# Two-layer hybrid SSD and pooling diffusion transformer with gated FFN

A Trainium2 kernel in Tile, and a series of changes to it. Each change is traced through the code, then its result is given.

Each of two layers runs a pooling path, a grouped bidirectional SSD scan, an output merge and a gated FFN over 512 latent columns; the 256 context columns pass through all of layer 0 and feed the scan of layer 1. `run` walks weight items: every product is three matmuls on hi/lo float32r halves (`mm3`), accumulated in a `pl` or `pc` PSUM bank and evacuated by the item's `ev`. Side work such as `ssd_gen`, `dt_gen` and `adaln` consists of Python generators, each advanced one step when `mm3` has added up `SLOT` units of matmul time and calls `tick`. `manual_schedule` fixes PE to program order; on the other engines, order comes from tracked tile dependencies, from tag slots and, around the table preload in `fin`, from `keep_in_program_order` and `issue_after`. PSUM holds one pool, `ps`, whose tags share eight banks.

## The inputs

The reference program's inputs, by name, type and shape:

~~~text
x: float32 [1, 512, 1024]
c: float32 [1, 1024]
ctx: float32 [1, 256, 1024]
c_ctx: float32 [1024]
w_ada: float32 [2, 1024, 6144]
b_ada: float32 [2, 6144]
g_mix: float32 [2, 1024]
w_in: float32 [2, 1024, 9280]
conv_w: float32 [2, 5, 4096]
conv_b: float32 [2, 4096]
dt_bias: float32 [2, 2, 32]
a_log: float32 [2, 2, 32]
d_skip: float32 [2, 2, 32]
ssd_norm_w: float32 [2, 2048]
w_ssd_out: float32 [2, 2048, 1024]
pool_w: float32 [2, 4, 256, 256]
pool_scale: float32 [2, 1024]
w_pool_out: float32 [2, 1024, 1024]
w_out: float32 [2, 1024, 1024]
g_ffn: float32 [2, 1024]
w_gate_up: float32 [2, 1024, 5632]
w_down: float32 [2, 2816, 1024]
g_final: float32 [1024]
~~~

## The kernel

This version passes the check below.

~~~python
from contextlib import ExitStack
import numpy as np
import concourse.bass as bass
import concourse.tile as tile
from concourse import mybir
from concourse._compat import with_exitstack
F32 = mybir.dt.float32
F32R = mybir.dt.float32r
AF = mybir.ActivationFunctionType
ALU = mybir.AluOpType
PSUM = bass.MemoryType.PSUM
DRAM = bass.MemoryType.DRAM
P = 128
LAT, CTX = 512, 256
W = LAT + CTX
KT = 8
CO = 514
CW = CO + CTX
GROUPS = 8
EPS = 1e-6
HID = 2816
HT = HID // P
FPARTS = ((0, 8), (8, 8), (16, 6))
C_GMIX, C_GFFN, C_CW, C_CB, C_D0, C_D1 = 0, 8, 16, 176, 208, 224
C_SW, C_PS, C_BADA, C_DTB, C_ALOG, C_GFIN = 240, 256, 264, 312, 313, 377
NPK = 385
M_ID, M_LE, M_GE, M_GT, M_LT, M_ONE, M_MEAN, M_GMEAN = (i * P for i in range(8))
LOG1P = (0.999999999271439, -0.4999998172448636, 0.33332569182057536, -0.2498739275057332,
         0.19891537473050444, -0.16108631911400692, 0.12425102890284874, -0.0825353315392931,
         0.04155762209256862, -0.01344483078864869, 0.0020376904634758827)
SLOT = 2600.0
class _W:
    def __init__(self, k, src, n, lo):
        self.k, self.src, self.n, self.lo, self.t = k, src, n, lo, None
    def get(self):
        if self.t is None:
            self.t = self.k.load_w(self.src, self.n, self.lo)
        return self.t
class _K:
    def __init__(self, ctx, tc):
        self.tc, self.nc = tc, tc.nc
        self.uid = 0
        self.side, self.t = [], 0.0
        self.cst = ctx.enter_context(self.pool("cst", 1))
        self.wp = ctx.enter_context(self.pool("wp", 2))
        self.ps = ctx.enter_context(tc.tile_pool(name="ps", bufs=1, space=PSUM))
        self.dr = ctx.enter_context(tc.tile_pool(name="dr", bufs=1, space=DRAM))
    def pool(self, name, bufs, side="left"):
        return self.tc.tile_pool(name=name, bufs=bufs, side=side, reuse_waits="tile")
    def nm(self, s):
        self.uid += 1
        return f"{s}_{self.uid}"
    def tile(self, pool, tag, bufs, shape, dt=F32):
        return pool.tile(shape, dt, tag=tag, bufs=bufs, name=self.nm(tag))
    def psum(self, tag):
        return self.ps.tile([P, 512], F32, tag=tag, bufs={"pl": 2, "py": 2}.get(tag, 1), name=self.nm(tag))
    def dscr(self, name, shape):
        return self.dr.tile(shape, F32, tag=name, name=name)
    def load_w(self, src, n, lo_eng):
        nc = self.nc
        raw = self.tile(self.wp, "raw", 3, [P, 1024])
        nc.sync.dma_start(raw[:, :n], src)
        hi = self.tile(self.wp, "whi", 2, [P, 1024], F32R)
        lo = self.tile(self.wp, "wlo", 2, [P, 1024], F32R)
        with self.tc.high_priority():
            nc.scalar.copy(hi[:, :n], raw[:, :n])
            e = nc.vector if lo_eng == "V" else nc.gpsimd
            e.tensor_tensor(lo[:, :n], raw[:, :n], hi[:, :n].bitcast(F32), op=ALU.subtract)
        return hi, lo
    def W(self, src, n=1024, lo="V"):
        return _W(self, src, n, lo)
    def tick(self):
        self.t = 0.0
        for g in list(self.side):
            if next(g, StopIteration) is StopIteration:
                self.side.remove(g)
    def drain(self):
        while self.side:
            self.tick()
    def mm3(self, o, w, off, act, c0, c1, first, last, m=P):
        T = self.nc.tensor
        hi, lo = w.get()
        wh, wl = hi[:, off:off + m], lo[:, off:off + m]
        ah, al = act
        T.matmul(o, wh, ah[:, c0:c1], start=first, stop=False)
        T.matmul(o, wl, ah[:, c0:c1], start=False, stop=False)
        T.matmul(o, wh, al[:, c0:c1], start=False, stop=last)
        self.t += 3 * (c1 - c0) / 2.37
        if self.t >= SLOT:
            self.tick()
    def run(self, items, nxt=None):
        for i, it in enumerate(items):
            it["w"].get()
            n = items[i + 1]["w"] if i + 1 < len(items) else nxt
            if n is not None:
                n.get()
            acts, m = it["acts"], it.get("m", P)
            offs = it.get("offs") or [k * m for k in range(len(acts))]
            for c0, c1 in it["rg"]:
                if c0 >= LAT:
                    o = self.psum("pc")[:m, :c1 - c0]
                else:
                    o = self.psum("pl")[:m, :c1 - c0]
                for k, a in enumerate(acts):
                    self.mm3(o, it["w"], offs[k], a, c0, c1, k == 0, k == len(acts) - 1, m)
                it["ev"](o, c0, c1)
FULL = ((0, LAT), (LAT, W))
LATR = ((0, LAT),)
CTXR = ((LAT, W),)
HALVES = (((0, 256),), ((256, 512),))
@with_exitstack
def tile_hybrid_ssd_pool_dit(ctx, tc, xin, cond, wada, pk, win, wdt, wso, wpw, wpo, wo, wgu, wdn,
                             masks, rcount, out):
    nc = tc.nc
    V, A, G, T = nc.vector, nc.scalar, nc.gpsimd, nc.tensor
    K = _K(ctx, tc)
    ctx.enter_context(tc.manual_schedule(engines={mybir.EngineType.PE}))
    cst = K.cst
    mk = cst.tile([P, 8 * P], F32, name="mk")
    nc.sync.dma_start(mk[:], masks)
    ident = mk[:, M_ID:M_ID + P]
    epst = cst.tile([P, 1], F32, name="epst")
    V.memset(epst[:], EPS)
    cnd = cst.tile([P, KT, 2], F32, name="cnd")
    nc.sync.dma_start(cnd[:], cond)
    scnd = cst.tile([P, KT, 32], F32, name="scnd")
    V.memset(scnd[:], 0.0)
    A.activation(scnd[:, :, 0:2], cnd[:], AF.Silu)
    pks, mods, dsk, aneg = [], [], [], []
    for l in range(2):
        t = cst.tile([P, NPK], F32, name=f"pk{l}")
        nc.sync.dma_start(t[:], pk[l])
        pks.append(t)
        mods.append(cst.tile([P, 6, KT, 2], F32, name=f"mod{l}"))
        d = cst.tile([P, 16], F32, name=f"dsk{l}")
        G.tensor_tensor(d[:], t[:, C_D0:C_D0 + 16], t[:, C_D1:C_D1 + 16], op=ALU.add)
        dsk.append(d)
        a = cst.tile([P, 64], F32, name=f"aneg{l}")
        A.activation(a[:], t[:, C_ALOG:C_ALOG + 64], AF.Exp)
        G.tensor_scalar(a[:], a[:], -1.0, 0.0, op0=ALU.mult, op1=ALU.add)
        aneg.append(a)
    scaled = {1: C_GMIX, 4: C_GFFN}
    def adaln_section(l, s, pool, bufs):
        acc = K.psum("py")[:, :256]
        for k in range(KT):
            for hf in range(2):
                w = K.tile(pool, "wada", bufs, [P, 512])
                c0 = s * 1024 + hf * 512
                nc.sync.dma_start(w[:], wada[l, k * P:(k + 1) * P, c0:c0 + 512])
                for q in range(2):
                    j = 2 * hf + q
                    T.matmul(acc[32 * j:32 * j + 32, :], scnd[:, k, :], w[:, q * 256:(q + 1) * 256],
                             start=k == 0, stop=k == KT - 1, tile_position=(0, 32 * j), skip_group_check=True)
                yield
        row = K.tile(pool, "adarow", 1, [P, 256])
        V.tensor_copy(row[:], acc)
        yield
        tp = K.psum("py")
        for h in range(2):
            T.transpose(tp[:, h * P:(h + 1) * P], row[:, h * P:(h + 1) * P], ident)
        m = mods[l][:, s]
        b = pks[l][:, C_BADA + s * KT:C_BADA + (s + 1) * KT]
        for h in range(2):
            V.tensor_tensor(m[:, h::2, :],
                            tp[:, h * P:(h + 1) * P].rearrange("p (j c) -> p j c", c=32)[:, :, 0:2],
                            b[:, h::2].unsqueeze(2).to_broadcast([P, 4, 2]), op=ALU.add)
        if s in scaled:
            g = pks[l][:, scaled[s]:scaled[s] + KT].unsqueeze(2).to_broadcast([P, KT, 2])
            V.scalar_tensor_tensor(m, m, 1.0, g, op0=ALU.add, op1=ALU.mult)
        yield
    def adaln(secs, pool, bufs):
        for l, s in secs:
            yield from adaln_section(l, s, pool, bufs)
    class Rms:
        def __init__(self, pool, c0, c1, eng=V):
            self.pool, self.c0, self.c1, self.acc, self.eng = pool, c0, c1, None, eng
            self.r = None
        def add(self, t):
            c0, c1 = self.c0, self.c1
            q = K.tile(self.pool, "tmp", 4, [P, W])
            A.activation(q[:, c0:c1], t[:, c0:c1], AF.Square)
            if self.acc is None:
                self.acc = q
            else:
                self.eng.tensor_tensor(self.acc[:, c0:c1], self.acc[:, c0:c1], q[:, c0:c1], op=ALU.add)
        def fin(self, mask, early=False):
            c0, c1 = self.c0, self.c1
            r = K.tile(self.pool, "tmp", 4, [P, W])
            self.r = r
            for a in range(c0, c1, 512):
                b = min(c1, a + 512)
                o = K.psum("pcb")[:, :b - a]
                T.matmul(o, mk[:, mask:mask + P], self.acc[:, a:b], start=True, stop=True)
                ld = A.preload_act_table_set("natural_log_exp_and_others")
                tc.keep_in_program_order(ld)
                with tc.issue_after(ld.ins):
                    A.activation(r[:, a:b], o, AF.Ln, bias=epst[:])
                A.activation(r[:, a:b], r[:, a:b], AF.Exp, scale=-0.5)
                yield
    def norm_apply(rms, xt, acts, l, s, j):
        c0, c1 = rms.c0, rms.c1
        if rms.r is None:
            for _ in rms.fin(M_MEAN):
                pass
        r = rms.r
        for k in range(KT):
            t = K.tile(rms.pool, "tmp", 4, [P, W])
            hi, lo = acts[k]
            sh = mods[l][:, s, k, j:j + 1]
            V.scalar_tensor_tensor(t[:, c0:c1], xt[k][:, c0:c1], mods[l][:, s + 1, k, j:j + 1], r[:, c0:c1],
                                   op0=ALU.mult, op1=ALU.mult)
            A.activation(hi[:, c0:c1], t[:, c0:c1], AF.Identity, bias=sh)
            V.scalar_tensor_tensor(lo[:, c0:c1], t[:, c0:c1], sh, hi[:, c0:c1].bitcast(F32),
                                   op0=ALU.add, op1=ALU.subtract)
    def norm_gen(rms, *a):
        yield
        norm_apply(rms, *a)
    def pairs(pool, n=KT):
        return [(K.tile(pool, "h", 16, [P, W], F32R), K.tile(pool, "h", 16, [P, W], F32R)) for _ in range(n)]
    def split(t, hi, lo, n):
        A.copy(hi[:, :n], t[:, :n])
        V.tensor_tensor(lo[:, :n], t[:, :n], hi[:, :n].bitcast(F32), op=ALU.subtract)
    def pool_path(l, acts, cx, dp, first, nxt):
        n = W if cx else LAT
        rg = FULL if cx else LATR
        mdram, D = [], {}
        with K.pool(f"pp{l}", 2) as pp:
            if cx:
                K.side.append(adaln([(0, 2), (0, 4), (0, 3), (0, 5)], pp, 3))
            us = []
            for i in range(2):
                u = pp.tile([P, 912], F32, tag="pu", name=K.nm("pu"))
                ul = u[:, :640].rearrange("p (r w) -> p r w", w=80)
                G.memset(ul[:, :, 0:8], 0.0)
                G.memset(ul[:, :, 72:80], 0.0)
                G.memset(u[:, 640:648], 0.0)
                G.memset(u[:, 904:912], 0.0)
                us.append((u, ul))
            rcs, pms, qs, ths = {}, {}, {}, {}
            def u_item(i):
                gi = i // 2
                u, ul = us[i % 2]
                def ev(o, c0, c1):
                    if c0 == 0:
                        A.copy(ul[:, :, 8:72], o.rearrange("p (r w) -> p r w", w=64))
                    else:
                        A.copy(u[:, 648:904], o)
                    if c1 == n:
                        fin()
                def fin():
                    if gi not in rcs:
                        rcs[gi] = K.tile(pp, "rc", 2, [P, W])
                        nc.sync.dma_start(rcs[gi][:, :n], rcount[gi:gi + 1, :n].to_broadcast([P, n]))
                    rc = rcs[gi]
                    s = K.tile(pp, "sw", 2, [P, 912])
                    e = 912 if cx else 640
                    V.tensor_tensor(s[:, :e - 1], u[:, :e - 1], u[:, 1:e], op=ALU.add)
                    ln = e - 1
                    for st in range(1, gi + 1):
                        sh = 1 << st
                        ln -= sh
                        G.tensor_tensor(s[:, :ln], s[:, :ln], s[:, sh:sh + ln], op=ALU.add)
                    pm = K.tile(pp, "pm", 2, [P, W])
                    o = 8 - (1 << gi)
                    r3 = lambda t: t[:, :LAT].rearrange("p (r w) -> p r w", w=64)
                    V.tensor_tensor(r3(pm), s[:, :640].rearrange("p (r w) -> p r w", w=80)[:, :, o:o + 64], r3(rc),
                                    op=ALU.mult)
                    V.tensor_tensor(r3(pm), r3(pm), ul[:, :, 8:72], op=ALU.subtract)
                    if cx:
                        V.tensor_tensor(pm[:, LAT:], s[:, 640 + o:640 + o + CTX], rc[:, LAT:], op=ALU.mult)
                        V.tensor_tensor(pm[:, LAT:], pm[:, LAT:], u[:, 648:904], op=ALU.subtract)
                    pms[i] = (K.tile(pp, "pq", 20, [P, W], F32R), K.tile(pp, "pq", 20, [P, W], F32R))
                    split(pm, *pms[i], n)
                return dict(w=first if i == 0 and first else K.W(win[l, 48 + i]), acts=acts, rg=rg, ev=ev)
            pww = {}
            def pw_item(gi, ct):
                r = gi // 2
                if r not in pww:
                    pww[r] = K.W(wpw[l, r])
                base = ((gi % 2) * 2 + ct) * 256
                qi = 2 * gi + ct
                def ev(o, c0, c1):
                    if c0 == 0:
                        qs[qi] = (K.tile(pp, "pq", 20, [P, W], F32R), K.tile(pp, "pq", 20, [P, W], F32R),
                                  K.tile(pp, "pm", 2, [P, W]))
                    hi, lo, t = qs[qi]
                    A.activation(t[:, c0:c1], o, AF.Copy, scale=pks[l][:, C_PS + qi:C_PS + qi + 1])
                    if c1 == n:
                        split(t, hi, lo, n)
                return dict(w=pww[r], acts=[pms[2 * gi], pms[2 * gi + 1]], offs=[base, base + P], rg=rg, ev=ev)
            def gp_item(c):
                def ev(o, c0, c1):
                    if c0 == 0:
                        ths[c] = K.tile(pp, "th", 3, [P, W])
                    A.activation(ths[c][:, c0:c1], o, AF.Tanh, scale=0.5)
                return dict(w=K.W(win[l, 64 + c]), acts=acts, rg=rg, ev=ev)
            def po_item(c):
                def ev(o, c0, c1):
                    th = ths[c]
                    V.scalar_tensor_tensor(th[:, c0:c1], th[:, c0:c1], 1.0, o, op0=ALU.add, op1=ALU.mult)
                    if c1 == n:
                        d = K.dscr(f"m{c}", [P, W])
                        nc.sync.dma_start(d[:, :n], th[:, :n])
                        mdram.append(d)
                return dict(w=K.W(wpo[l, c]), acts=[qs[k][:2] for k in range(KT)], rg=rg, ev=ev)
            def dt_item():
                def ev(o, c0, c1):
                    if c0 == 0:
                        D["tp"] = tc.tile_pool(name=f"dtmp{l}", bufs=1, reuse_waits="tile")
                        D["tpp"] = D["tp"].__enter__()
                        D["raw"] = D["tpp"].tile([64, W], F32, name=K.nm("dtraw"))
                    A.activation(D["raw"][:, c0:c1], o, AF.Identity, bias=pks[l][:64, C_DTB:C_DTB + 1])
                return dict(w=K.W(wdt[l], 512), acts=acts, m=64, rg=FULL, ev=ev)
            gp = [gp_item(c) for c in range(KT)]
            K.run([u_item(i) for i in range(8)] + [dt_item()], gp[0]["w"])
            K.side.append(dt_gen(l, D, dp))
            pw = lambda gi: [pw_item(gi, 0), pw_item(gi, 1)]
            K.run([gp[0]] + pw(0) + pw(1) + [gp[1]] + pw(2) + pw(3) + [gp[2]])
            po = [po_item(c) for c in range(KT)]
            seq = []
            for c in range(KT):
                seq.append(po[c])
                if c + 3 < KT:
                    seq.append(gp[c + 3])
            K.run(seq, nxt)
            K.drain()
            D["tp"].__exit__(None, None, None)
        return mdram, D
    def dt_gen(l, D, dp):
        tp = D["tpp"]
        raw = D["raw"]
        yield
        t = K.psum("ptr")
        for c in range(6):
            T.transpose(t[:, c * 64:(c + 1) * 64], raw[:, c * P:(c + 1) * P], ident[:64, :64])
        v = tp.tile([P, 384], F32, name=K.nm("dtv"))
        V.tensor_copy(v[:], t[:, :384])
        e = tp.tile([P, 384], F32, name=K.nm("dte"))
        V.tensor_scalar(e[:], v[:], -1.0, 0.0, op0=ALU.mult, op1=ALU.add)
        V.tensor_tensor(e[:], e[:], v[:], op=ALU.min)
        A.activation(e[:], e[:], AF.Exp)
        q = tp.tile([P, 384], F32, name=K.nm("dtq"))
        V.tensor_scalar(q[:], e[:], LOG1P[10], 0.0, op0=ALU.mult, op1=ALU.add)
        for k in range(9, -1, -1):
            V.scalar_tensor_tensor(q[:], q[:], LOG1P[k], e[:], op0=ALU.add, op1=ALU.mult)
        dt = dp.tile([P, 6, 64], F32, name=K.nm("dt"))
        V.scalar_tensor_tensor(dt[:].rearrange("p a b -> p (a b)"), v[:], 0.0, q[:], op0=ALU.max, op1=ALU.add)
        da = tp.tile([P, 2, 6, 32], F32, name=K.nm("da"))
        V.tensor_tensor(da[:].rearrange("p d c h -> p c d h"),
                        dt[:].rearrange("p c (d h) -> p c d h", d=2),
                        aneg[l][:].rearrange("p (d h) -> p d h", d=2).unsqueeze(1).to_broadcast([P, 6, 2, 32]),
                        op=ALU.mult)
        for _ in range(5):
            yield
        daf = da[:].rearrange("p d c h -> p (d c h)")
        cum = K.psum("ptr")
        T.matmul(cum[:, :192], mk[:, M_LE:M_LE + P], daf[:, :192], start=True, stop=True)
        T.matmul(cum[:, 192:384], mk[:, M_GE:M_GE + P], daf[:, 192:], start=True, stop=True)
        aj = dp.tile([P, 6, 64], F32, name=K.nm("aj"))
        A.copy(aj[:].rearrange("p c (d h) -> p c d h", d=2),
               cum[:, :384].rearrange("p (d c h) -> p c d h", d=2, c=6))
        tot = K.psum("pst")
        T.matmul(tot[:, :384], mk[:, M_ONE:M_ONE + P], daf, start=True, stop=True)
        dec = dp.tile([P, 2, 6, 32], F32, name=K.nm("dec"))
        A.activation(dec[:].rearrange("p d c h -> p (d c h)"), tot[:, :384], AF.Exp)
        suf = K.psum("pcb")
        T.matmul(suf[:, :192], mk[:, M_GT:M_GT + P], daf[:, :192], start=True, stop=True)
        T.matmul(suf[:, 192:384], mk[:, M_LT:M_LT + P], daf[:, 192:], start=True, stop=True)
        wend = dp.tile([P, 6, 64], F32, name=K.nm("wend"))
        A.activation(wend[:].rearrange("p c (d h) -> p c d h", d=2),
                     suf[:, :384].rearrange("p (d c h) -> p c d h", d=2, c=6), AF.Exp)
        V.tensor_tensor(wend[:], wend[:], dt[:], op=ALU.mult)
        yield
        yield
        arow = K.dscr("arow", [6, 64, P])
        erow = K.dscr("erow", [64, W])
        ar = tp.tile([64, W], F32, name=K.nm("ar"))
        er = raw
        t1, t2 = K.psum("ptr"), K.psum("pst")
        for c in range(6):
            o = t1[:64, c * P:(c + 1) * P] if c < 4 else t2[:64, (c - 4) * P:(c - 3) * P]
            T.transpose(o, aj[:, c, :], ident)
        V.tensor_copy(ar[:, :LAT], t1[:64, :])
        V.tensor_copy(ar[:, LAT:], t2[:64, :CTX])
        A.activation(er[:], ar[:], AF.Exp)
        nc.sync.dma_start(arow[:].rearrange("c r t -> r c t"), ar[:].rearrange("r (c t) -> r c t", t=P))
        nc.sync.dma_start(erow[:], er[:])
        D.update(dt=dt, aj=aj, dec=dec, wend=wend, arow=arow, erow=erow)
    def ssd_gen(l, g, cvs, z, D, pool, yndram):
        full = l == 0
        n = W if full else LAT
        x, B, C = (cvs["x0"], cvs["x1"]), cvs["B"], cvs["C"]
        h0 = 4 * g
        off = lambda c: P * c if c < 4 else CO + P * (c - 4)
        tok, cs, wts, dst = {}, {}, {}, {}
        order = (4, 5, 0, 1, 2, 3)
        eorder = order if full else order[2:]
        y = []
        bank = {}
        dirs = {3: (1,), 0: (0,)}
        def s1(c):
            o = off(c)
            tr = K.psum("ptr")
            for i, s in enumerate((x[0], x[1], B)):
                T.transpose(tr[:, i * P:(i + 1) * P], s[:, o:o + P], ident)
            f = full or c < 4
            if f:
                T.matmul(tr[:, 384:512], B[:, o:o + P], C[:, o:o + P], start=True, stop=True)
            e = 512 if f else 384
            tk = K.tile(pool, "tok", 6, [P, 512])
            A.copy(tk[:, :e], tr[:, :e])
            tok[c] = tk
            xw = K.tile(pool, "xw", 2, [P, 2, 4, 64])
            ds = dirs.get(c, (0, 1))
            d0, nd = ds[0], len(ds)
            G.tensor_tensor(xw[:, d0:d0 + nd],
                            tk[:, :256].rearrange("p (h q) -> p h q", h=4).unsqueeze(1).to_broadcast([P, nd, 4, 64]),
                            D["wend"][:, c, :].rearrange("p (d h) -> p d h", d=2)[:, d0:d0 + nd, h0:h0 + 4]
                            .unsqueeze(3).to_broadcast([P, nd, 4, 64]), op=ALU.mult)
            cs[c] = xw
        def step(d, dst_, src, c):
            t = K.tile(pool, "sct", 2, [P, 256])
            G.tensor_tensor(t[:].rearrange("p (h q) -> p h q", h=4),
                            cs[src][:, d, :].rearrange("p (h q) -> p h q", h=4),
                            D["dec"][:, d, c, h0:h0 + 4].unsqueeze(2).to_broadcast([P, 4, 64]), op=ALU.mult)
            V.tensor_tensor(cs[dst_][:, d, :], cs[dst_][:, d, :], t[:], op=ALU.add)
        def s2(c):
            ds = dirs.get(c, (0, 1))
            c0, c1 = ds[0] * 256, (ds[-1] + 1) * 256
            xw = cs[c]
            st = K.psum("pst")
            T.matmul(st[:, c0:c1], tok[c][:, 256:384], xw[:].rearrange("p d h q -> p (d h q)")[:, c0:c1],
                     start=True, stop=True)
            s_ = K.tile(pool, "cs", 6, [P, 2, 256])
            A.copy(s_[:].rearrange("p d q -> p (d q)")[:, c0:c1], st[:, c0:c1])
            cs[c] = s_
            if c == 5:
                step(0, 5, 4, 5)
                step(1, 4, 5, 4)
            elif c in (0, 1, 2):
                step(0, c, 5 if c == 0 else c - 1, c)
            elif c == 3:
                for b in (3, 2, 1):
                    step(1, b, 4 if b == 3 else b + 1, b)
        def cb(c):
            ab = K.tile(pool, "ab", 3, [P, 2, 4, P])
            for d in range(2):
                r0 = d * 32 + h0
                nc.sync.dma_start(ab[:, d], D["arow"][c:c + 1, r0:r0 + 4, :].to_broadcast([P, 4, P]))
            ajv = D["aj"][:, c, :].rearrange("p (d h) -> p d h", d=2)[:, :, h0:h0 + 4]
            G.tensor_tensor(ab[:], ab[:], ajv.unsqueeze(3).to_broadcast([P, 2, 4, P]), op=ALU.subtract)
            abf = ab[:].rearrange("p d h i -> p d (h i)")
            V.tensor_tensor(abf[:, 0], abf[:, 0], abf[:, 1], op=ALU.min)
            A.activation(abf[:, 0], abf[:, 0], AF.Exp)
            cm = K.tile(pool, "cbm", 2, [P, 2, P])
            G.tensor_tensor(cm[:], tok[c][:, 384:512].unsqueeze(1).to_broadcast([P, 2, P]),
                            mk[:, M_LE:M_LE + 2 * P].rearrange("p (a b) -> p a b", a=2), op=ALU.mult)
            wt = K.tile(pool, "wt", 3, [P, 4, P])
            for h in range(4):
                A.activation(wt[:, h], cm[:, 0], AF.Copy, scale=D["dt"][:, c, h0 + h:h0 + h + 1])
            for h in range(4):
                V.scalar_tensor_tensor(wt[:, h], cm[:, 1], D["dt"][:, c, 32 + h0 + h:33 + h0 + h],
                                       wt[:, h], op0=ALU.mult, op1=ALU.add)
            V.tensor_tensor(wt[:], wt[:], ab[:, 0], op=ALU.mult)
            wts[c] = wt
        def intra(c):
            if c == 4:
                bank["c"] = K.psum("py")
            if c == 0:
                bank[0], bank[1] = K.psum("py"), K.psum("py")
            for pr in range(2):
                o = (bank[pr][:, c * P:(c + 1) * P] if c < 4 else
                     bank["c"][:, pr * 256 + (c - 4) * P:pr * 256 + (c - 3) * P])
                for q in range(2):
                    h = 2 * pr + q
                    T.matmul(o[q * 64:(q + 1) * 64, :], tok[c][:, h * 64:(h + 1) * 64],
                             wts[c][:, h], start=True, stop=True, tile_position=(0, 64 * q), skip_group_check=True)
            if c in (3, 5):
                for pr in range(2):
                    if len(y) < 2:
                        y.append(K.tile(pool, "y", 2, [P, W]))
                    dd = dsk[l][:, 2 * g + pr:2 * g + pr + 1]
                    if c == 3:
                        V.scalar_tensor_tensor(y[pr][:, :LAT], x[pr][:, :LAT], dd, bank[pr][:],
                                               op0=ALU.mult, op1=ALU.add)
                    else:
                        V.scalar_tensor_tensor(y[pr][:, LAT:], x[pr][:, CO:CO + CTX], dd,
                                               bank["c"][:, pr * 256:(pr + 1) * 256], op0=ALU.mult, op1=ALU.add)
        sin = [{5: 4, 0: 5, 1: 0, 2: 1, 3: 2}, {4: 5, 3: 4, 2: 3, 1: 2, 0: 1}]
        def inter(pr, d):
            ea = K.tile(pool, "ea", 2, [P, W])
            for q in range(2):
                r = d * 32 + h0 + 2 * pr + q
                nc.sync.dma_start(ea[q * 64:(q + 1) * 64, :n], D["erow"][r:r + 1, :n].to_broadcast([64, n]))
            yb = K.psum("py")
            for c in range(4):
                T.matmul(yb[:, c * P:(c + 1) * P], cs[sin[d][c]][:, d, pr * P:(pr + 1) * P],
                         C[:, c * P:(c + 1) * P], start=True, stop=True)
            V.tensor_tensor(ea[:, :LAT], ea[:, :LAT], yb[:], op=ALU.mult)
            G.tensor_tensor(y[pr][:, :LAT], y[pr][:, :LAT], ea[:, :LAT], op=ALU.add)
            if full:
                c = 5 if d == 0 else 4
                yb = K.psum("pcb")
                T.matmul(yb[:, :P], cs[sin[d][c]][:, d, pr * P:(pr + 1) * P],
                         C[:, off(c):off(c) + P], start=True, stop=True)
                V.tensor_tensor(ea[:, c * P:(c + 1) * P], ea[:, c * P:(c + 1) * P], yb[:, :P], op=ALU.mult)
                G.tensor_tensor(y[pr][:, c * P:(c + 1) * P], y[pr][:, c * P:(c + 1) * P],
                                ea[:, c * P:(c + 1) * P], op=ALU.add)
        lag = 3
        nE = len(eorder)
        sh = 0 if full else 2
        for t in range(max(8, 1 + sh + nE + lag)):
            if t < 6:
                s1(order[t])
            if 2 <= t < 8:
                s2(order[t - 2])
            i = t - 1 - sh
            if 0 <= i < nE:
                cb(eorder[i])
            i -= lag
            if 0 <= i < nE:
                intra(eorder[i])
            yield
        for pr in range(2):
            for d in range(2):
                inter(pr, d)
                yield
        rms = Rms(pool, 0, n, G)
        while len(z) < 3:
            yield
        for pr in range(2):
            V.tensor_tensor(y[pr][:, :n], y[pr][:, :n], z[pr][:, :n], op=ALU.mult)
            rms.add(y[pr])
        yield
        yield
        yield from rms.fin(M_GMEAN)
        r = rms.r
        for pr in range(2):
            i = 2 * g + pr
            V.scalar_tensor_tensor(y[pr][:, :n], y[pr][:, :n], pks[l][:, C_SW + i:C_SW + i + 1], r[:, :n],
                                   op0=ALU.mult, op1=ALU.mult)
            hi, lo = K.tile(pool, "yr", 2, [P, W], F32R), K.tile(pool, "yr", 2, [P, W], F32R)
            split(y[pr], hi, lo, n)
            dh, dl = K.dscr(f"ynh{i}", [P, W]), K.dscr(f"ynl{i}", [P, W])
            nc.sync.dma_start(dh[:, :n], hi[:, :n].bitcast(F32))
            nc.sync.dma_start(dl[:, :n], lo[:, :n].bitcast(F32))
            yndram.append((dh, dl))
    def final_gen(rms, xt):
        yield
        for _ in rms.fin(M_MEAN):
            pass
        r = rms.r
        c0, c1 = rms.c0, rms.c1
        for k in range(KT):
            V.scalar_tensor_tensor(xt[k][:, c0:c1], xt[k][:, c0:c1], pks[1][:, C_GFIN + k:C_GFIN + k + 1],
                                   r[:, c0:c1], op0=ALU.mult, op1=ALU.mult)
            nc.sync.dma_start(out[k * P:(k + 1) * P, c0:c1], xt[k][:, c0:c1])
    xd = [K.dscr(f"xs{k}", [P, W]) for k in range(KT)]
    def x_tiles(pool):
        return [K.tile(pool, "x", 8, [P, W]) for _ in range(KT)]
    hpool = K.pool("h0", 16, "right")
    hp = hpool.__enter__()
    h1 = pairs(hp)
    with K.pool("s0", 2) as sp:
        xt = x_tiles(sp)
        rl, rc_ = Rms(sp, 0, LAT), Rms(sp, LAT, W)
        for k in range(KT):
            nc.sync.dma_start(xt[k][:], xin[k * P:(k + 1) * P, :])
        for r_ in (rl, rc_):
            for k in range(KT):
                r_.add(xt[k])
        for r_ in (rl, rc_):
            for _ in r_.fin(M_MEAN):
                pass
        for _ in adaln([(0, 1), (0, 0)], sp, 16):
            pass
        norm_apply(rl, xt, h1, 0, 0, 0)
        norm_apply(rc_, xt, h1, 0, 0, 1)
    first = None
    for l in range(2):
        cx = l == 0
        n = W if cx else LAT
        rg = FULL if cx else LATR
        with K.pool(f"dp{l}", 1) as dp:
            w0 = K.W(win[l, 16 + 16])
            mdram, D = pool_path(l, h1, cx, dp, first, w0)
            gdram, yndram = [], []
            with K.pool(f"sd{l}", 2) as sd:
                ups = []
                for i in range(2):
                    u = sd.tile([P, 774], F32, tag="up", bufs=2, name=K.nm("up"))
                    for c0 in (0, 514, 772):
                        G.memset(u[:, c0:c0 + 2], 0.0)
                    ups.append(u)
                cnt = [0]
                def conv_item(ci, key, out_, w=None, lo="V"):
                    r = FULL if (cx or key != "C") else LATR
                    def ev(o, c0, c1):
                        if c0 == 0:
                            out_["u"] = ups[cnt[0] % 2]
                            cnt[0] += 1
                        u = out_["u"]
                        A.copy(u[:, 2:514] if c0 == 0 else u[:, 516:772], o)
                        if c1 != r[-1][1]:
                            return
                        e = CW if len(r) == 2 else LAT
                        t = K.tile(sd, "cv", 7, [P, CW])
                        cw = lambda i: pks[l][:, C_CW + i * 32 + ci:C_CW + i * 32 + ci + 1]
                        G.tensor_scalar(t[:, :e], u[:, 2:2 + e], cw(2), pks[l][:, C_CB + ci:C_CB + ci + 1],
                                        op0=ALU.mult, op1=ALU.add)
                        for i in (0, 1, 3, 4):
                            V.scalar_tensor_tensor(t[:, :e], u[:, i:i + e], cw(i), t[:, :e],
                                                   op0=ALU.mult, op1=ALU.add)
                        A.activation(t[:, :e], t[:, :e], AF.Silu)
                        out_[key] = t
                    return dict(w=w or K.W(win[l, 16 + ci], lo=lo), acts=h1, rg=r, ev=ev)
                def z_item(ci, zs):
                    def ev(o, c0, c1):
                        if c0 == 0:
                            zs.append(K.tile(sd, "z", 2, [P, W]))
                        A.activation(zs[-1][:, c0:c1], o, AF.Silu)
                        if c1 == n and len(zs) == 2:
                            zs.append(True)
                    return dict(w=K.W(win[l, ci], lo="G"), acts=h1, rg=rg, ev=ev)
                def gate_item(c):
                    st = {}
                    def ev(o, c0, c1):
                        if c0 == 0:
                            st["t"] = K.tile(sd, "tmp", 4, [P, W])
                        A.activation(st["t"][:, c0:c1], o, AF.Tanh, scale=0.5)
                        if c1 == n:
                            d = K.dscr(f"g{c}", [P, W])
                            nc.sync.dma_start(d[:, :n], st["t"][:, :n])
                            gdram.append(d)
                    return dict(w=K.W(win[l, 56 + c]), acts=h1, rg=rg, ev=ev)
                def a_items(g, o, w=None):
                    return [conv_item(16 + g, "B", o, w), conv_item(24 + g, "C", o, lo="G"),
                            conv_item(2 * g, "x0", o), conv_item(2 * g + 1, "x1", o, lo="G")]
                cur = {}
                its = [a_items(0, cur, w0)]
                outs = [cur]
                zs = [[] for _ in range(GROUPS)]
                for g in range(GROUPS):
                    o = {}
                    outs.append(o)
                    its.append((a_items(g + 1, o) if g + 1 < GROUPS else []) +
                               [z_item(2 * g + i, zs[g]) for i in range(2)] +
                               ([gate_item(c) for c in range(KT)] if g + 1 == GROUPS else []))
                wn = K.W(wso[l, 0, 0])
                for j, it in enumerate(its):
                    if j > 0:
                        K.side.append(ssd_gen(l, j - 1, outs[j - 1], zs[j - 1], D, sd, yndram))
                    K.run(it, its[j + 1][0]["w"] if j + 1 < len(its) else wn)
                K.drain()
        qpool = K.pool(f"q{l}", 16, "left" if l == 0 else "right")
        qp = qpool.__enter__()
        with K.pool(f"ff{l}", 2) as sp:
            def loadyn(pool, i0):
                r = pairs(pool)
                for c0, c1 in rg:
                    for i in range(8):
                        for j in range(2):
                            nc.sync.dma_start(r[i][j][:, c0:c1].bitcast(F32), yndram[i0 + i][j][:, c0:c1])
                return r
            p1 = {}
            yn0 = loadyn(hp, 0)
            yn1 = loadyn(qp, 8)
            def so0_item(c, w=None):
                def ev(o, c0, c1):
                    if c0 == 0:
                        p1[c] = K.tile(sp, "x", 8, [P, W])
                    A.copy(p1[c][:, c0:c1], o)
                return dict(w=w or K.W(wso[l, c, 0]), acts=yn0, rg=rg, ev=ev)
            merged = []
            def so1_item(c):
                def ev(o, c0, c1):
                    V.tensor_tensor(p1[c][:, c0:c1], p1[c][:, c0:c1], o, op=ALU.add)
                    if c1 < n:
                        return
                    th = K.tile(sp, "th", 2, [P, W])
                    nc.sync.dma_start(th[:, :n], gdram[c][:, :n])
                    m = K.tile(sp, "mt", 2, [P, W])
                    nc.sync.dma_start(m[:, :n], mdram[c][:, :n])
                    V.scalar_tensor_tensor(th[:, :n], th[:, :n], 1.0, p1[c][:, :n], op0=ALU.add, op1=ALU.mult)
                    G.tensor_tensor(th[:, :n], th[:, :n], m[:, :n], op=ALU.add)
                    hi, lo = pairs(hp, 1)[0]
                    A.activation(hi[:, :n], th[:, :n], AF.Copy, scale=0.5)
                    V.scalar_tensor_tensor(lo[:, :n], th[:, :n], 0.5, hi[:, :n].bitcast(F32),
                                           op0=ALU.mult, op1=ALU.subtract)
                    merged.append((hi, lo))
                return dict(w=K.W(wso[l, c, 1]), acts=yn1, rg=rg, ev=ev)
            xt = []
            def resid(c, s, o, c0, c1):
                j = 0 if c0 < LAT else 1
                V.scalar_tensor_tensor(xt[c][:, c0:c1], o, mods[l][:, s, c, j:j + 1], xt[c][:, c0:c1],
                                       op0=ALU.mult, op1=ALU.add)
            def wo_item(c, r, rms, w=None):
                def ev(o, c0, c1):
                    resid(c, 2, o, c0, c1)
                    rms.add(xt[c])
                return dict(w=w or K.W(wo[l, c], lo="V" if r is splits[0] else "G"), acts=merged, rg=r, ev=ev)
            splits = (LATR, CTXR) if cx else HALVES
            nw = K.W(wo[l, 0])
            K.run([so0_item(c, wn if c == 0 else None) for c in range(KT)] + [so1_item(c) for c in range(KT)], nw)
            for k in range(KT):
                xt.append(K.tile(sp, "x", 8, [P, W]))
                nc.sync.dma_start(xt[k][:, :n], xin[k * P:(k + 1) * P, :n] if l == 0 else xd[k][:, :n])
            h2 = pairs(qp)
            rmss = [Rms(sp, *r[0]) for r in splits]
            gw0 = K.W(wgu[l, 0], lo="G")
            for i, r in enumerate(splits):
                nw2 = K.W(wo[l, 0], lo="G") if i == 0 else gw0
                K.run([wo_item(c, r, rmss[i], nw if c == 0 else None) for c in range(KT)], nw2)
                nw = nw2
                K.side.append(norm_gen(rmss[i], xt, h2, l, 3, 0 if r[0][0] < LAT else 1))
            if l == 0:
                K.side.append(adaln([(1, s) for s in (1, 0, 2, 4, 3, 5)], sp, 3))
            gus, act = {}, {}
            def gu_items(i, r, w=None, lo="V"):
                def ev_a(o, c0, c1):
                    if c0 == r[0][0]:
                        gus[i] = K.tile(sp, "th", 2, [P, W])
                    A.activation(gus[i][:, c0:c1], o, AF.Silu)
                def ev_b(o, c0, c1):
                    sa = gus[i]
                    if i not in act:
                        act[i] = pairs(hp, 1)[0]
                    hi, lo = act[i]
                    V.tensor_tensor(sa[:, c0:c1], sa[:, c0:c1], o, op=ALU.mult)
                    if c1 == r[-1][1]:
                        a, b = r[0][0], c1
                        A.copy(hi[:, a:b], sa[:, a:b])
                        V.tensor_tensor(lo[:, a:b], sa[:, a:b], hi[:, a:b].bitcast(F32), op=ALU.subtract)
                return [dict(w=w or K.W(wgu[l, i], lo=lo), acts=h2, rg=r, ev=ev_a),
                        dict(w=K.W(wgu[l, HT + i], lo=lo), acts=h2, rg=r, ev=ev_b)]
            def dn_item(p, c, r, rms):
                f0, fn = FPARTS[p]
                def ev(o, c0, c1):
                    resid(c, 5, o, c0, c1)
                    if rms:
                        rms.add(xt[c])
                return dict(w=K.W(wdn[l, c, :, f0 * P:(f0 + fn) * P], fn * P, "G" if r is splits[1] else "V"),
                            acts=[act[k] for k in range(f0, f0 + fn)], rg=r, ev=ev)
            for p, (f0, fn) in enumerate(FPARTS):
                its = []
                i0 = f0
                if p == 0:
                    for j, r in enumerate(splits):
                        for i in range(2):
                            its += gu_items(i, r, gw0 if i == 0 and j == 0 else None, "G")
                    i0 = 2
                for i in range(i0, f0 + fn):
                    its += gu_items(i, rg)
                K.run(its)
                if p < 2:
                    K.run([dn_item(p, c, rg, None) for c in range(KT)])
                else:
                    rmss = [Rms(sp, *r[0]) for r in splits]
                    if l == 0:
                        h1 = pairs(qp)
                        first = K.W(win[1, 48])
                    for i, r in enumerate(splits):
                        K.run([dn_item(p, c, r, rmss[i]) for c in range(KT)], first if l == 0 and i == 1 else None)
                        if l == 0:
                            K.side.append(norm_gen(rmss[i], xt, h1, 1, 0, i))
                        else:
                            K.side.append(final_gen(rmss[i], xt))
                        if i == 0 and l == 0:
                            for k in range(KT):
                                nc.sync.dma_start(xd[k][:, :LAT], xt[k][:, :LAT])
                    K.drain()
        hpool.__exit__(None, None, None)
        hpool, hp = qpool, qp
    hpool.__exit__(None, None, None)
_ORDER = ["xin", "cond", "wada", "pk", "win", "wdt", "wso", "wpw", "wpo", "wo", "wgu", "wdn", "masks", "rcount"]
def _tiles(w):
    k, n = w.shape
    return np.ascontiguousarray(w.reshape(k // P, P, n // P, P).transpose(2, 1, 0, 3).reshape(n // P, P, k))
def _pc(v):
    return v.reshape(-1, P).T
def _pack(i):
    f = {}
    f["xin"] = np.concatenate([i["x"][0].T, i["ctx"][0].T], axis=1)
    f["cond"] = np.stack([_pc(i["c"][0]), _pc(i["c_ctx"])], axis=2)
    f["wada"] = i["w_ada"]
    pk = np.zeros((2, P, NPK), np.float32)
    for l in range(2):
        t = pk[l]
        t[:, C_GMIX:C_GMIX + 8] = _pc(i["g_mix"][l])
        t[:, C_GFFN:C_GFFN + 8] = _pc(i["g_ffn"][l])
        t[:, C_CW:C_CW + 160] = _pc(i["conv_w"][l].reshape(-1))
        t[:, C_CB:C_CB + 32] = _pc(i["conv_b"][l])
        for d, c0 in enumerate((C_D0, C_D1)):
            t[:, c0:c0 + 16] = _pc(np.repeat(i["d_skip"][l, d], 64))
        t[:, C_SW:C_SW + 16] = _pc(i["ssd_norm_w"][l])
        t[:, C_PS:C_PS + 8] = _pc(i["pool_scale"][l])
        t[:, C_BADA:C_BADA + 48] = _pc(i["b_ada"][l])
        t[:64, C_DTB] = i["dt_bias"][l].reshape(-1)
        t[:, C_ALOG:C_ALOG + 64] = i["a_log"][l].reshape(1, 64)
        t[:, C_GFIN:C_GFIN + 8] = _pc(i["g_final"])
    f["pk"] = pk
    w = i["w_in"]
    main = np.concatenate([w[:, :, :6144], w[:, :, 6208:7232], w[:, :, 7232:]], axis=2)
    f["win"] = np.stack([_tiles(main[l]) for l in range(2)])
    f["wdt"] = np.stack([w[l, :, 6144:6208].reshape(8, P, 64).transpose(1, 0, 2).reshape(P, 512) for l in range(2)])
    f["wso"] = np.stack([_tiles(i["w_ssd_out"][l]).reshape(8, P, 2, 1024).transpose(0, 2, 1, 3) for l in range(2)])
    f["wpw"] = i["pool_w"].reshape(2, 2, 2, 2, P, 2, P).transpose(0, 1, 4, 2, 5, 3, 6).reshape(2, 2, P, 1024)
    f["wpo"] = np.stack([_tiles(i["w_pool_out"][l]) for l in range(2)])
    f["wo"] = np.stack([_tiles(i["w_out"][l]) for l in range(2)])
    f["wgu"] = np.stack([_tiles(i["w_gate_up"][l]) for l in range(2)])
    f["wdn"] = np.stack([_tiles(i["w_down"][l]) for l in range(2)])
    k, j = np.arange(P)[:, None], np.arange(P)[None, :]
    one = np.ones((P, P))
    f["masks"] = np.concatenate([k == j, k <= j, k >= j, k > j, k < j, one, one / 1024, one / 256],
                                axis=1).astype(np.float32)
    rc = np.zeros((4, W), np.float32)
    for gi, kk in enumerate((2, 4, 8, 16)):
        for c0, reps, ln in ((0, 8, 64), (LAT, 1, CTX)):
            t = np.arange(ln)
            cnt = np.clip(t + kk // 2, 0, ln) - np.clip(t - kk // 2, 0, ln)
            rc[gi, c0:c0 + reps * ln] = np.tile(1.0 / cnt, reps)
    f["rcount"] = rc
    return {k: np.ascontiguousarray(v) for k, v in f.items()}
def kernel(**inputs):
    import concourse.bacc as bacc
    from concourse.bass_utils import run_bass_kernel_spmd
    packed = _pack({k: np.asarray(v) for k, v in inputs.items()})
    nc = bacc.Bacc("TRN2", target_bir_lowering=False, num_devices=1)
    arrays, args = {}, []
    for name in _ORDER:
        a = packed[name]
        arrays[f"in_{name}"] = a
        args.append(nc.dram_tensor(f"in_{name}", a.shape, mybir.dt.from_np(a.dtype), kind="ExternalInput").ap())
    args.append(nc.dram_tensor("out_0", (1024, LAT), F32, kind="ExternalOutput").ap())
    with tile.TileContext(nc) as tc:
        tile_hybrid_ssd_pool_dit(tc, *args)
    r = run_bass_kernel_spmd(nc, [arrays], core_ids=[0])
    o = r.results[0]["out_0"]
    return np.ascontiguousarray(o.T)[None]
~~~

## The check

Each version is built for the chip and then run in the instruction-level simulator with its race detector on. The run must end, and the outputs must be finite and agree with the reference within bounds. A version can fail by a data race (a PSUM bank conflict among them), a semaphore race, a deadlock, NaN or inf, wrong values, a read of memory that it has not written, or a refusal by the build. The simulator fills memory that was never written with NaN and refuses most reads of bytes that still belong to an earlier tile. Tile gives a tile its slot at its first write; tiles of one tag take their slots in the order in which the code first writes them, while other ready work may be reordered; a deadlock over slots is found when the kernel is built.

## Change 1, to the kernel above

~~~diff
--- before.py
+++ after.py
@@ -53,7 +53,7 @@
     def tile(self, pool, tag, bufs, shape, dt=F32):
         return pool.tile(shape, dt, tag=tag, bufs=bufs, name=self.nm(tag))
     def psum(self, tag):
-        return self.ps.tile([P, 512], F32, tag=tag, bufs={"pl": 2, "py": 2}.get(tag, 1), name=self.nm(tag))
+        return self.ps.tile([P, 512], F32, tag=tag, bufs={"pl": 2, "py": 2, "ptr": 2}.get(tag, 1), name=self.nm(tag))
     def dscr(self, name, shape):
         return self.dr.tile(shape, F32, tag=name, name=name)
     def load_w(self, src, n, lo_eng):
@@ -189,12 +189,9 @@
             self.r = r
             for a in range(c0, c1, 512):
                 b = min(c1, a + 512)
-                o = K.psum("pcb")[:, :b - a]
+                o = K.psum("pst")[:, :b - a]
                 T.matmul(o, mk[:, mask:mask + P], self.acc[:, a:b], start=True, stop=True)
-                ld = A.preload_act_table_set("natural_log_exp_and_others")
-                tc.keep_in_program_order(ld)
-                with tc.issue_after(ld.ins):
-                    A.activation(r[:, a:b], o, AF.Ln, bias=epst[:])
+                A.activation(r[:, a:b], o, AF.Ln, bias=epst[:])
                 A.activation(r[:, a:b], r[:, a:b], AF.Exp, scale=-0.5)
                 yield
     def norm_apply(rms, xt, acts, l, s, j):
@@ -363,7 +360,7 @@
         T.matmul(tot[:, :384], mk[:, M_ONE:M_ONE + P], daf, start=True, stop=True)
         dec = dp.tile([P, 2, 6, 32], F32, name=K.nm("dec"))
         A.activation(dec[:].rearrange("p d c h -> p (d c h)"), tot[:, :384], AF.Exp)
-        suf = K.psum("pcb")
+        suf = K.psum("ptr")
         T.matmul(suf[:, :192], mk[:, M_GT:M_GT + P], daf[:, :192], start=True, stop=True)
         T.matmul(suf[:, 192:384], mk[:, M_LT:M_LT + P], daf[:, 192:], start=True, stop=True)
         wend = dp.tile([P, 6, 64], F32, name=K.nm("wend"))
@@ -394,9 +391,9 @@
         off = lambda c: P * c if c < 4 else CO + P * (c - 4)
         tok, cs, wts, dst = {}, {}, {}, {}
         order = (4, 5, 0, 1, 2, 3)
-        eorder = order if full else order[2:]
+        eorder = (0, 1, 2, 3, 4, 5) if full else (0, 1, 2, 3)
         y = []
-        bank = {}
+        bank, eas = {}, {}
         dirs = {3: (1,), 0: (0,)}
         def s1(c):
             o = off(c)
@@ -455,7 +452,7 @@
             cm = K.tile(pool, "cbm", 2, [P, 2, P])
             G.tensor_tensor(cm[:], tok[c][:, 384:512].unsqueeze(1).to_broadcast([P, 2, P]),
                             mk[:, M_LE:M_LE + 2 * P].rearrange("p (a b) -> p a b", a=2), op=ALU.mult)
-            wt = K.tile(pool, "wt", 3, [P, 4, P])
+            wt = K.tile(pool, "wt", 4, [P, 4, P])
             for h in range(4):
                 A.activation(wt[:, h], cm[:, 0], AF.Copy, scale=D["dt"][:, c, h0 + h:h0 + h + 1])
             for h in range(4):
@@ -488,10 +485,16 @@
                                                bank["c"][:, pr * 256:(pr + 1) * 256], op0=ALU.mult, op1=ALU.add)
         sin = [{5: 4, 0: 5, 1: 0, 2: 1, 3: 2}, {4: 5, 3: 4, 2: 3, 1: 2, 0: 1}]
         def inter(pr, d):
-            ea = K.tile(pool, "ea", 2, [P, W])
+            ea = K.tile(pool, "ea", 2, [P, LAT])
+            if full:
+                ec = K.tile(pool, "ec", 4, [P, P])
             for q in range(2):
                 r = d * 32 + h0 + 2 * pr + q
-                nc.sync.dma_start(ea[q * 64:(q + 1) * 64, :n], D["erow"][r:r + 1, :n].to_broadcast([64, n]))
+                nc.sync.dma_start(ea[q * 64:(q + 1) * 64, :LAT], D["erow"][r:r + 1, :LAT].to_broadcast([64, LAT]))
+                if full:
+                    c = 5 if d == 0 else 4
+                    nc.sync.dma_start(ec[q * 64:(q + 1) * 64, :],
+                                      D["erow"][r:r + 1, c * P:(c + 1) * P].to_broadcast([64, P]))
             yb = K.psum("py")
             for c in range(4):
                 T.matmul(yb[:, c * P:(c + 1) * P], cs[sin[d][c]][:, d, pr * P:(pr + 1) * P],
@@ -499,32 +502,38 @@
             V.tensor_tensor(ea[:, :LAT], ea[:, :LAT], yb[:], op=ALU.mult)
             G.tensor_tensor(y[pr][:, :LAT], y[pr][:, :LAT], ea[:, :LAT], op=ALU.add)
             if full:
+                eas[pr, d] = ec
+        def inter_ctx():
+            yb = K.psum("py")
+            for i, (pr, d) in enumerate(eas):
                 c = 5 if d == 0 else 4
-                yb = K.psum("pcb")
-                T.matmul(yb[:, :P], cs[sin[d][c]][:, d, pr * P:(pr + 1) * P],
+                T.matmul(yb[:, i * P:(i + 1) * P], cs[sin[d][c]][:, d, pr * P:(pr + 1) * P],
                          C[:, off(c):off(c) + P], start=True, stop=True)
-                V.tensor_tensor(ea[:, c * P:(c + 1) * P], ea[:, c * P:(c + 1) * P], yb[:, :P], op=ALU.mult)
-                G.tensor_tensor(y[pr][:, c * P:(c + 1) * P], y[pr][:, c * P:(c + 1) * P],
-                                ea[:, c * P:(c + 1) * P], op=ALU.add)
-        lag = 3
-        nE = len(eorder)
-        sh = 0 if full else 2
-        for t in range(max(8, 1 + sh + nE + lag)):
-            if t < 6:
-                s1(order[t])
-            if 2 <= t < 8:
-                s2(order[t - 2])
-            i = t - 1 - sh
-            if 0 <= i < nE:
-                cb(eorder[i])
-            i -= lag
-            if 0 <= i < nE:
-                intra(eorder[i])
-            yield
+            for i, (pr, d) in enumerate(eas):
+                c = 5 if d == 0 else 4
+                ea = eas[pr, d]
+                V.tensor_tensor(ea[:, :P], ea[:, :P], yb[:, i * P:(i + 1) * P], op=ALU.mult)
+                G.tensor_tensor(y[pr][:, c * P:(c + 1) * P], y[pr][:, c * P:(c + 1) * P], ea[:, :P], op=ALU.add)
+        at = {}
+        for i, c in enumerate(order):
+            at.setdefault(i, []).append((s1, (c,)))
+            at.setdefault(i + 3, []).append((s2, (c,)))
+        t0 = 3
+        for i, c in enumerate(eorder):
+            t = t0 + i + (1 if c > 3 else 0)
+            at.setdefault(t, []).append((cb, (c,)))
+            at.setdefault(t + 4, []).append((intra, (c,)))
+        t = t0 + 4 + (9 if full else 5)
         for pr in range(2):
             for d in range(2):
-                inter(pr, d)
-                yield
+                at.setdefault(t, []).append((inter, (pr, d)))
+                t += 1
+        if full:
+            at.setdefault(t, []).append((inter_ctx, ()))
+        for i in range(t + 1):
+            for f, a in at.get(i, ()):
+                f(*a)
+            yield
         rms = Rms(pool, 0, n, G)
         while len(z) < 3:
             yield
~~~

The change retires the `pcb` tag, gives `ptr` two slots, drops the activation-table preload from `fin`, and reschedules `ssd_gen`, with context-chunk inter terms gathered in `inter_ctx`. Two things are to be checked: whether the remaining `ps` tags fit PSUM's eight banks, and whether no PE instruction of the next group's `s2` waits, through `pst` and `cs`, on `inter_ctx` matmuls issued after it.

`psum` gives `pl`, `py` and `ptr` two banks each, `pc` and `pst` one. `fin` takes `pst`, `suf` takes `ptr`, the context terms `py`; `pcb` has no user. Eight banks fit.

An `mm3` adds 648 for 512 columns, 324 for 256; a tick needs nine units of 324. Layer 0 items take alternately two and three ticks, so six items give 15: group 6 enters `its[8]` at step 15, and group 7's step k shares its step 15 + k. Group 7's first `s2` (step 3) follows `inter(1, 0)`, the last reader of `cs[0]`; its second follows `inter(1, 1)`. Neither needs `inter_ctx`, step 20.

`its[8]` opens with group 7's two `z_item` entries. Four ticks, steps 15 to 18, precede the second's context matmuls, which need the single `pc` slot. The first's context product holds it until `A.activation(zs[-1][:, c0:c1], o, AF.Silu)` gets a `z` slot. Group 6 holds both `z` slots until `y[pr]` is multiplied by `z[pr]`, and `y[pr]` needs `inter_ctx`. Its matmuls stand behind the blocked ones in PE's fixed order, which closes the circle.

Verdict: it deadlocks.

Result: the version deadlocked.

~~~text
DeadlockException: Deadlock detected!
Tile h_1413_8811 (needed by I-8827, InstDMACopy from kernel.py::672) is waiting for a slot of tag 'h' of pool 'h0' (bufs=16); all of that tag's slots are held by h_10_113, h_11_114, h_12_115, h_13_116, h_14_117, h_15_118, h_16_119, h_1_104, h_2_105, h_3_106, h_4_107, h_5_108, h_6_109, h_7_110, h_8_111, h_9_112.
Tile ec_1372_8492 (needed by I-8494, InstDMACopy from kernel.py::496) is waiting for a slot of tag 'ec' of pool 'sd0' (bufs=4); all of that tag's slots are held by ec_1256_7797, ec_1268_7857, ec_1274_7894, ec_1287_7962.
Tile z_1261_7818 (needed by I-7819, InstActivation from kernel.py::630) is waiting for a slot of tag 'z' of pool 'sd0' (bufs=2); all of that tag's slots are held by z_1239_7658, z_1246_7728.
[cut]
~~~

## Change 2, to the kernel above

~~~diff
--- before.py
+++ after.py
@@ -28,7 +28,7 @@
 LOG1P = (0.999999999271439, -0.4999998172448636, 0.33332569182057536, -0.2498739275057332,
          0.19891537473050444, -0.16108631911400692, 0.12425102890284874, -0.0825353315392931,
          0.04155762209256862, -0.01344483078864869, 0.0020376904634758827)
-SLOT = 2600.0
+SLOT = 2150.0
 class _W:
     def __init__(self, k, src, n, lo):
         self.k, self.src, self.n, self.lo, self.t = k, src, n, lo, None
@@ -53,7 +53,7 @@
     def tile(self, pool, tag, bufs, shape, dt=F32):
         return pool.tile(shape, dt, tag=tag, bufs=bufs, name=self.nm(tag))
     def psum(self, tag):
-        return self.ps.tile([P, 512], F32, tag=tag, bufs={"pl": 2, "py": 2}.get(tag, 1), name=self.nm(tag))
+        return self.ps.tile([P, 512], F32, tag=tag, bufs={"pl": 2, "py": 2, "ptr": 2}.get(tag, 1), name=self.nm(tag))
     def dscr(self, name, shape):
         return self.dr.tile(shape, F32, tag=name, name=name)
     def load_w(self, src, n, lo_eng):
@@ -70,7 +70,7 @@
     def W(self, src, n=1024, lo="V"):
         return _W(self, src, n, lo)
     def tick(self):
-        self.t = 0.0
+        self.t = max(0.0, self.t - SLOT)
         for g in list(self.side):
             if next(g, StopIteration) is StopIteration:
                 self.side.remove(g)
@@ -363,7 +363,7 @@
         T.matmul(tot[:, :384], mk[:, M_ONE:M_ONE + P], daf, start=True, stop=True)
         dec = dp.tile([P, 2, 6, 32], F32, name=K.nm("dec"))
         A.activation(dec[:].rearrange("p d c h -> p (d c h)"), tot[:, :384], AF.Exp)
-        suf = K.psum("pcb")
+        suf = K.psum("ptr")
         T.matmul(suf[:, :192], mk[:, M_GT:M_GT + P], daf[:, :192], start=True, stop=True)
         T.matmul(suf[:, 192:384], mk[:, M_LT:M_LT + P], daf[:, 192:], start=True, stop=True)
         wend = dp.tile([P, 6, 64], F32, name=K.nm("wend"))
@@ -394,9 +394,9 @@
         off = lambda c: P * c if c < 4 else CO + P * (c - 4)
         tok, cs, wts, dst = {}, {}, {}, {}
         order = (4, 5, 0, 1, 2, 3)
-        eorder = order if full else order[2:]
+        eorder = (0, 1, 2, 3, 4, 5) if full else (0, 1, 2, 3)
         y = []
-        bank = {}
+        bank, eas = {}, {}
         dirs = {3: (1,), 0: (0,)}
         def s1(c):
             o = off(c)
@@ -455,7 +455,7 @@
             cm = K.tile(pool, "cbm", 2, [P, 2, P])
             G.tensor_tensor(cm[:], tok[c][:, 384:512].unsqueeze(1).to_broadcast([P, 2, P]),
                             mk[:, M_LE:M_LE + 2 * P].rearrange("p (a b) -> p a b", a=2), op=ALU.mult)
-            wt = K.tile(pool, "wt", 3, [P, 4, P])
+            wt = K.tile(pool, "wt", 4, [P, 4, P])
             for h in range(4):
                 A.activation(wt[:, h], cm[:, 0], AF.Copy, scale=D["dt"][:, c, h0 + h:h0 + h + 1])
             for h in range(4):
@@ -488,10 +488,16 @@
                                                bank["c"][:, pr * 256:(pr + 1) * 256], op0=ALU.mult, op1=ALU.add)
         sin = [{5: 4, 0: 5, 1: 0, 2: 1, 3: 2}, {4: 5, 3: 4, 2: 3, 1: 2, 0: 1}]
         def inter(pr, d):
-            ea = K.tile(pool, "ea", 2, [P, W])
+            ea = K.tile(pool, "ea", 2, [P, LAT])
+            if full:
+                ec = K.tile(pool, "ec", 4, [P, P])
             for q in range(2):
                 r = d * 32 + h0 + 2 * pr + q
-                nc.sync.dma_start(ea[q * 64:(q + 1) * 64, :n], D["erow"][r:r + 1, :n].to_broadcast([64, n]))
+                nc.sync.dma_start(ea[q * 64:(q + 1) * 64, :LAT], D["erow"][r:r + 1, :LAT].to_broadcast([64, LAT]))
+                if full:
+                    c = 5 if d == 0 else 4
+                    nc.sync.dma_start(ec[q * 64:(q + 1) * 64, :],
+                                      D["erow"][r:r + 1, c * P:(c + 1) * P].to_broadcast([64, P]))
             yb = K.psum("py")
             for c in range(4):
                 T.matmul(yb[:, c * P:(c + 1) * P], cs[sin[d][c]][:, d, pr * P:(pr + 1) * P],
@@ -499,32 +505,38 @@
             V.tensor_tensor(ea[:, :LAT], ea[:, :LAT], yb[:], op=ALU.mult)
             G.tensor_tensor(y[pr][:, :LAT], y[pr][:, :LAT], ea[:, :LAT], op=ALU.add)
             if full:
+                eas[pr, d] = ec
+        def inter_ctx():
+            yb = K.psum("py")
+            for i, (pr, d) in enumerate(eas):
                 c = 5 if d == 0 else 4
-                yb = K.psum("pcb")
-                T.matmul(yb[:, :P], cs[sin[d][c]][:, d, pr * P:(pr + 1) * P],
+                T.matmul(yb[:, i * P:(i + 1) * P], cs[sin[d][c]][:, d, pr * P:(pr + 1) * P],
                          C[:, off(c):off(c) + P], start=True, stop=True)
-                V.tensor_tensor(ea[:, c * P:(c + 1) * P], ea[:, c * P:(c + 1) * P], yb[:, :P], op=ALU.mult)
-                G.tensor_tensor(y[pr][:, c * P:(c + 1) * P], y[pr][:, c * P:(c + 1) * P],
-                                ea[:, c * P:(c + 1) * P], op=ALU.add)
-        lag = 3
-        nE = len(eorder)
-        sh = 0 if full else 2
-        for t in range(max(8, 1 + sh + nE + lag)):
-            if t < 6:
-                s1(order[t])
-            if 2 <= t < 8:
-                s2(order[t - 2])
-            i = t - 1 - sh
-            if 0 <= i < nE:
-                cb(eorder[i])
-            i -= lag
-            if 0 <= i < nE:
-                intra(eorder[i])
-            yield
+            for i, (pr, d) in enumerate(eas):
+                c = 5 if d == 0 else 4
+                ea = eas[pr, d]
+                V.tensor_tensor(ea[:, :P], ea[:, :P], yb[:, i * P:(i + 1) * P], op=ALU.mult)
+                G.tensor_tensor(y[pr][:, c * P:(c + 1) * P], y[pr][:, c * P:(c + 1) * P], ea[:, :P], op=ALU.add)
+        at = {}
+        for i, c in enumerate(order):
+            at.setdefault(i, []).append((s1, (c,)))
+            at.setdefault(i + 3, []).append((s2, (c,)))
+        t0 = 3
+        for i, c in enumerate(eorder):
+            t = t0 + i + (1 if c > 3 else 0)
+            at.setdefault(t, []).append((cb, (c,)))
+            at.setdefault(t + 4, []).append((intra, (c,)))
+        t = t0 + 4 + (9 if full else 5)
         for pr in range(2):
             for d in range(2):
-                inter(pr, d)
-                yield
+                at.setdefault(t, []).append((inter, (pr, d)))
+                t += 1
+        if full:
+            at.setdefault(t, []).append((inter_ctx, ()))
+        for i in range(t + 1):
+            for f, a in at.get(i, ()):
+                f(*a)
+            yield
         rms = Rms(pool, 0, n, G)
         while len(z) < 3:
             yield
~~~

The change shortens `SLOT`, carries leftover time across ticks, gives `ptr` two slots, moves `suf` to `ptr`, and reschedules `ssd_gen` with context-chunk inter terms gathered in `inter_ctx`. Two things are to be checked: whether `inter_ctx` reads its `cs` tiles before the next group's `s2` needs their slots, and whether the slots of all tags still used in `ps` fit PSUM's eight banks.

`at` puts `inter_ctx` at step 20 and a group's first `s2` at step 3. A layer 0 item is eight `mm3` calls of 648 and eight of 324; six items make 46,663. With the remainder carried over, that is 21 or 22 ticks of 2150. A group thus runs steps 0 to 20 during its own list of items, and `inter_ctx` has read `cs[4]` and `cs[5]` before the next group's `s2` asks for a slot. Layer 1 has no `inter_ctx`.

Each `ps` tile is `[P, 512]` in F32: 2048 bytes per partition, one bank. The tags drawn are `pl`, `pc`, `py`, `ptr`, `pst` and `pcb`. `suf` and the context terms have left `pcb`, but `fin` still contains `o = K.psum("pcb")[:, :b - a]`, so the tag keeps its slot.

With `"ptr": 2` the count is 2 + 2 + 2 for `pl`, `py` and `ptr`, and 1 + 1 + 1 for `pc`, `pst` and `pcb`: nine banks, 18 KiB. The Trainium skill's PSUM page gives eight banks, 16 KiB, per partition. The pool cannot be placed, whatever the tick order.

Verdict: the build refuses it.

Result: the version was refused by the build.

~~~text
ValueError: Not enough space for pool "ps" with 18 kb per partition, max_allocated=0 in MemoryType.PSUM. There was 8 banks left
  Pool allocated at kernel.py:46
  line 848, in kernel: tile_hybrid_ssd_pool_dit(tc, *args)
~~~

## Change 3, to the kernel above

~~~diff
--- before.py
+++ after.py
@@ -192,8 +192,8 @@
                 o = K.psum("pcb")[:, :b - a]
                 T.matmul(o, mk[:, mask:mask + P], self.acc[:, a:b], start=True, stop=True)
                 ld = A.preload_act_table_set("natural_log_exp_and_others")
-                tc.keep_in_program_order(ld)
-                with tc.issue_after(ld.ins):
+                pass
+                if True:
                     A.activation(r[:, a:b], o, AF.Ln, bias=epst[:])
                 A.activation(r[:, a:b], r[:, a:b], AF.Exp, scale=-0.5)
                 yield
@@ -526,8 +526,6 @@
                 inter(pr, d)
                 yield
         rms = Rms(pool, 0, n, G)
-        while len(z) < 3:
-            yield
         for pr in range(2):
             V.tensor_tensor(y[pr][:, :n], y[pr][:, :n], z[pr][:, :n], op=ALU.mult)
             rms.add(y[pr])
@@ -619,8 +617,6 @@
                         if c0 == 0:
                             zs.append(K.tile(sd, "z", 2, [P, W]))
                         A.activation(zs[-1][:, c0:c1], o, AF.Silu)
-                        if c1 == n and len(zs) == 2:
-                            zs.append(True)
                     return dict(w=K.W(win[l, ci], lo="G"), acts=h1, rg=rg, ev=ev)
                 def gate_item(c):
                     st = {}
~~~

The change removes the ordering of the table preload and `Ln` in `fin`, and removes the wait in `ssd_gen` for both `z` tiles together with the marker that ended it. Two things are to be checked: whether `Ln` and `Exp` run with their functions' table set active in any ACT order, and whether both `z` tiles are fully written, in code order, before `ssd_gen` multiplies by them.

`fin` still traces the preload, but nothing ties `Ln` to it. The Trainium skill's page "ScalarE: Activation LUTs" says that a compiler pass puts a table load before every activation that needs one, and that one set holds both exp and ln. A different ACT order there costs only loads.

In layer 0 the loop is 10 steps and `inter` four, so the product with `z` is now step 14, the fifteenth tick. An `mm3` adds 648 or 324, and a tick needs nine units of 324. `adaln` outlasts the matmuls of `pool_path`, so `K.drain()` leaves `t` at zero; the four items of `its[0]` leave three units. The items of `its[1]` then take 2, 3, 2, 3, 2 and 3 ticks.

The fifteenth comes after the fifth of eight context `mm3` calls of the second `z_item`. Its `ev` has written `z[1]` only in columns 0 to 511. `V.tensor_tensor(y[pr][:, :n], y[pr][:, :n], z[pr][:, :n], op=ALU.mult)` reads 768. Columns 512 to 767 are written later in code order, so no edge makes the read wait, and it takes bytes an earlier tile left.

Verdict: it reads memory that it has not written, or goes out of bounds.

Result: the version read memory that it had not written, or went out of bounds.

~~~text
RuntimeError: Attempt to read data for sbuf tensor z_544_3466 (id: 433) accessed memory that's potentially conflicting with
  - th_364_2145 (line 54, id: 308)
~~~
